# A change to a kernel

A Trainium2 kernel in raw Bass. Each change is traced through the code before it is run; then its result is given, and at the end why.

## The inputs

From the reference program:

~~~python
D_MODEL = 2048
BATCH = 1
SEQ = 512
DEPTH = 1
D_MIX = D_MODEL
SSM_WIDTH = D_MIX // 2
SSM_GROUP = 16
SSM_GROUPS = SSM_WIDTH // SSM_GROUP
SSM_STATE = 64
SSM_CHUNK = 128
DIFF_WIDTH = D_MIX // 4
DIFF_HEADS = 4
DIFF_HEAD_DIM = DIFF_WIDTH // (2 * DIFF_HEADS)
DIFF_V_DIM = 2 * DIFF_HEAD_DIM
XATTN_WIDTH = D_MIX - SSM_WIDTH - DIFF_WIDTH
XATTN_HEADS = 4
XATTN_HEAD_DIM = XATTN_WIDTH // XATTN_HEADS
MEM_TOKENS = 256
ROPE_THETA = 10000.0
Q_BLOCK = 128
NORM_EPS = 1e-6
MASK_VALUE = -1e30
_first_inputs = first_inputs
_narrow_inputs = first_inputs
DEPTH_2 = 2
CTX_LEN = 256
GRID_W = 64
D_MIX_2 = D_MODEL
HEAD_DIM = 128
ATTN_W = D_MIX_2 // 2
N_HEADS = ATTN_W // HEAD_DIM
N_KV_HEADS = 2
GQA_GROUP = N_HEADS // N_KV_HEADS
KV_W = N_KV_HEADS * HEAD_DIM
POOL_W = D_MIX_2 // 4
POOL_WINDOWS = (2, 4, 8, 16)
POOL_GROUPS = len(POOL_WINDOWS)
POOL_GC = POOL_W // POOL_GROUPS
FOURIER_W = D_MIX_2 - ATTN_W - POOL_W
FOURIER_GROUPS = 4
OFF_Q = 0
OFF_K = OFF_Q + ATTN_W
def setup_inputs(seed=0):
    out = dict(first_inputs(seed))
    for name, value in second_inputs(seed + 1).items():
        if name != "x":
            out[name + "_2"] = value
    return out
def setup_inputs(seed=0):
    import zlib
    import numpy as np
    out = dict(_drawn_inputs(seed))
    spreads = {}
    factors = {'b_glu': 4.925,
     'c_2': 8.0,
     'ctx_2': 8.0,
     'c_ctx_2': 8.0,
     'ada_w_2': 8.0,
     'ada_b_2': 53.067,
     'norm_g_2': 8.0,
     'w_in_2': 8.0,
     'q_norm_g_2': 64.0,
     'k_norm_g_2': 64.0,
     'pool_w_2': 8.0,
     'pool_scale_2': 8.0,
     'fourier_w_2': 8.0,
     'w_out_2': 8.0,
     'final_norm_g_2': 7.946}
    for name, (base, spread) in spreads.items():
        noise = np.random.default_rng([zlib.crc32(name.encode()), seed]).standard_normal(out[name].shape)
        drawn = base * np.exp(spread * noise) if base else spread * noise
        out[name] = __import__('jax').numpy.asarray(drawn.astype(out[name].dtype))
    for name, factor in factors.items():
        out[name] = (out[name] * factor).astype(out[name].dtype)
    return out
~~~

## The kernel

This version passes the check below. Parts that the changes do not touch are left out, as marked.

~~~python
import math
from contextlib import ExitStack
import numpy as np
import concourse.bass as bass
from concourse import mybir
F32 = mybir.dt.float32
F32R = mybir.dt.float32r
I32 = mybir.dt.int32
ALU = mybir.AluOpType
ACT = mybir.ActivationFunctionType
AX = mybir.AxisListType
P = 128
D = 2048
KC = D // P
T = 512
CT = 256
W = T + CT
TB = T // P
IN1 = 5120 // P
IN2 = 4608 // P
# ... lines 21 to 26 left out
LAYERS = 2
HEADS2, KV2 = 8, 2
# ... lines 29 to 39 left out
        self.h, self.base = handle, CREDIT
    def at(self, n):
        return self.base + n
class Steps:
    def __init__(self, eng, count):
        self.eng, self.count = eng, count
        self.n = count.base
        self.steps = 0
        self.sem, self.now = count.h, self.n
    def step(self):
        self.n = self.n + 1
        self.steps += 1
        self.sem, self.now = self.count.h, self.n
        return self.sem
    def tell(self, count, n):
        self.sem, self.now = count.h, count.at(n)
        return self.sem
# ... lines 57 to 69 left out
        self.sem, self.now = self.count.h, self.n
    def end(self):
        self.count.base = self.n
def first(i):
    return isinstance(i, int) and i == 0
def row(ap, n):
    if isinstance(n, int):
        return ap[n]
    return ap[bass.ds(n, 1)].rearrange("a p n -> (a p) n")
def program(nc, cp, const, rope2, cn_sn, cs, invcnt, pos, x_in, mem_in, ctx_in, w_in, w_mem, w_glu,
            w_out, w_in2, w_out2, ada_w, ssm_b, ssm_c, pool_w, four_w, out):
    ctx = ExitStack()
    with ctx:
        def sb(name, shape, dt=F32):
            return ctx.enter_context(nc.sbuf_tensor(name, shape, dt))
        counts = []
        def count(name):
            counts.append(Count(ctx.enter_context(nc.semaphore(name))))
            return counts[-1]
        def dram(name, shape):
            return nc.dram_tensor(name, shape, F32, kind="Internal").ap()
        h_hi = sb("h_hi", [P, KC, W], F32R)
        h_lo = sb("h_lo", [P, KC, W], F32R)
        w_hi = sb("w_hi", [P, 2, D], F32R)
        w_lo = sb("w_lo", [P, 2, D], F32R)
        raw = sb("raw", [P, 4, D])
        xw = sb("xw", [P, KC * W])
        ident = sb("ident_sb", [P, P])
# ... lines 98 to 101 left out
        wide = sb("wide", [P, 3 * W])
# ... lines 103 to 106 left out
        stat = sb("stat", [P, 32])
# ... lines 108 to 110 left out
        psum = [ctx.enter_context(nc.psum_tensor(f"ps{i}", [P, 1024], F32)) for i in range(4)]
        def bank(i):
            return psum[i // 2][:, (i % 2) * 512:(i % 2 + 1) * 512]
# ... lines 114 to 116 left out
        proj2 = dram("proj2", [IN2, P, W])
        resid = dram("resid", [KC, P, W])
        mixd = dram("mixd", [8, P, W])
# ... lines 120 to 124 left out
        loaded = [count(f"loaded{i}") for i in range(8)]
        stored = [count(f"stored{i}") for i in range(4)]
# ... lines 127 to 131 left out
        staged = count("staged")
        va, vp, vv = count("steps_act"), count("steps_pool"), count("steps_vec")
# ... lines 134 to 141 left out
        s_ready, neg_max, exp_done, p_ready, t_ready, t_out, o_ready, o_read = (
# ... lines 143 to 145 left out
        (rope_in, mix_in, sq_done, sums_done, root_done, qn_done, rot_done, rot_read, q_done, up_in, uf_in, cnt_in,
         pgate_in, fgate_in, pool_st, four_st, chan_done, y_copied, four_done, pooled, pool_done, p_tanh, f_tanh,
         pool_out, four_out, resid_in, resid_out, mixd_in, mixd_hi, mixd_lo) = (count(n) for n in (
             "rope_in", "mix_in", "sq_done", "sums_done", "root_done", "qn_done", "rot_done", "rot_read", "q_done",
             "up_in", "uf_in", "cnt_in", "pgate_in", "fgate_in", "pool_st", "four_st", "chan_done", "y_copied",
             "four_done", "pooled", "pool_done", "p_tanh", "f_tanh", "pool_out", "four_out", "resid_in", "resid_out",
# ... lines 152 to 157 stand in the diff
        tanh_g, silu_done = count("tanh_g"), count("silu_done")
        sq_added, s_act, s_vec, ssm_out, e_done, cz_done = (count(n) for n in (
            "sq_added", "s_act", "s_vec", "ssm_out", "e_done", "cz_done"))
        turn_in, turn_out = count("turn_in"), count("turn_out")
        half_used, half_hi, half_lo, quarter_lo = (count(n) for n in ("half_used", "half_hi", "half_lo", "quarter_lo"))
        row_sums, sums_read, inverted = count("row_sums"), count("sums_read"), count("inverted")
        m1, m2, m3, m4, m5, m6 = (count(f"stage{i}") for i in range(1, 7))
        def linear(iters, wslot, nk, h0, segs, per_slot=1, store=None, act_out=None, vec_out=None,
# ... lines 166 to 172 left out
            def accs(par):
                return [bank(2 * par + q)[:, 0:b - a] for q, (a, b) in enumerate(segs)]
            def stage(par):
# ... lines 176 to 284 left out
                    def _(pool):
                        side.gpsimd(pool)
# ... lines 287 to 325 left out
        def prime(sp, wslot):
            for n in range(4):
                sp.dma_start(raw[:, n, :], wslot(n)).then_inc(raw_full[n].h, 16)
# ... lines 329 to 699 left out
            def take(size):
                at[0] += size
                return xw[:, at[0] - size:at[0]]
# ... lines 703 to 1029 left out
            def end(self):
                for c in range(8):
                    loaded[c].base += 48
                for m in (m1, m2, m3, m4, m5, m6, tanh_g, silu_done):
                    m.base += 8
        def glu():
# ... lines 1036 to 1155 left out
            m3.base += 8
            m4.base += 16
            m5.base += 2
            mix_in.base += 48
# ... lines 1160 to 1184 stand in the diff
            mx, nm, sm, rs = ([stat[:, 4 * q + z:4 * q + z + 1] for q in range(2)] for z in range(4))
            scale = float(P) ** -0.5
            nkv = heads // group
            cuts = [(0, T)] + ([(T, W)] if qcols > T else [])
            with nc.Block() as block:
                @block.sync
                def _(sp):
                    for i in range(heads):
# ... lines 1193 to 1214 stand in the diff
                def _(pe):
                    def values(kv):
                        pe.wait_ge(loaded[4].h, loaded[4].at(16 * (kv + 1)))
                        pe.wait_ge(sums_read.h, sums_read.at(kv * group))
                        for c in range(nch):
                            ins = pe.transpose(t_ps[:, c * P:(c + 1) * P], v_t[:, c * P:(c + 1) * P], ident[:])
                        ins.then_inc(m3.h, 1)
                    def scores(g):
                        i, u_ = divmod(g, nu)
                        kv = i // group
                        q0, k0, nk = units[u_]
# ... lines 1226 to 1237 left out
                    for i in range(heads):
                        kv = i // group
# ... lines 1240 to 1266 left out
                def _(pool):
                    for g in range(total):
                        u_ = g % nu
                        pool.wait_ge(inverted.h, inverted.at(g + 1))
                        pool.wait_ge(row_sums.h, row_sums.at(g // nu))
                        q0 = units[u_][0]
                        pool.tensor_tensor(diag[:, q0:q0 + P], ident[:], rs[g % 2].to_broadcast([P, P]), ALU.mult).then_inc(p_ready.h, 1)
                @block.scalar
                def _(act):
                    def v_out(kv):
                        act.wait_ge(m3.h, m3.at(kv + 1))
                        act.wait_ge(o_ready.h, o_ready.at(kv * group))
                        act.activation(v_sb.rearrange("p c d -> p (c d)"), t_ps[:, 0:nkeys], ACT.Copy).then_inc(m4.h, 1)
                    def exp(g):
                        nk = units[g % nu][2]
                        act.wait_ge(neg_max.h, neg_max.at(g + 1))
                        act.wait_ge(t_ready.h, t_ready.at(g - 1))
                        act.wait_ge(inverted.h, inverted.at(g - 1))
                        act.activation(p_sb[g % 2][:, 0:nk], s_ps[g % 2][:, 0:nk], ACT.Exp, bias=nm[g % 2],
                                       scale=scale, accum_out=sm[g % 2]).then_inc(exp_done.h, 1)
# ... lines 1287 to 1289 left out
                    for i in range(heads):
                        for u_ in range(nu):
                            g = nu * i + u_
                            if g + 2 < total:
# ... lines 1294 to 1306 stand in the diff
                        act.activation(h_hi[:, chunk0 + i, 0:qcols], res, ACT.Copy).then_inc(m6.h, 1)
                @block.vector
                def _(dve):
                    st = Steps(dve, vv)
                    def peak(g):
                        nk = units[g % nu][2]
                        dve.wait_ge(s_ready.h, s_ready.at(g + 1))
                        dve.tensor_reduce(mx[g % 2], s_ps[g % 2][:, 0:nk], AX.X, ALU.max).then_inc(st.step(), 1)
                        dve.wait_ge(st.sem, st.now)
                        dve.tensor_scalar(nm[g % 2], mx[g % 2], -scale, None, ALU.mult).then_inc(st.tell(neg_max, g + 1), 1)
                    def low(i):
                        dve.wait_ge(m6.h, m6.at(i + 1))
                        dve.tensor_tensor(h_lo[:, chunk0 + i, 0:qcols], res, h_hi[:, chunk0 + i, 0:qcols].bitcast(F32),
                                          ALU.subtract).then_inc(st.step(), 1)
                        dve.wait_ge(st.sem, st.now)
                    peak(0)
                    peak(1)
                    for i in range(heads):
                        for u_ in range(nu):
                            g = nu * i + u_
                            q0, k0, nk = units[u_]
                            dve.wait_ge(exp_done.h, exp_done.at(g + 1))
                            dve.wait_ge(p_ready.h, p_ready.at(g - 1))
                            dve.reciprocal(rs[g % 2], sm[g % 2]).then_inc(inverted.h, 1)
                            dve.wait_ge(t_ready.h, t_ready.at(g + 1))
                            if u_ == 0:
                                dve.wait_ge(o_ready.h, o_ready.at(i))
                            dve.tensor_copy(pt[:, k0 // P:(k0 + nk) // P, q0:q0 + P],
                                            t_ps[:, 0:nk].rearrange("p (c q) -> p c q", q=P)).then_inc(t_out.h, 1)
                            if g + 2 < total:
                                peak(g + 2)
                        dve.wait_ge(m1.h, m1.at(i + 1))
                        dve.scalar_tensor_tensor(th, th, 1.0, g_sb, ALU.add, ALU.mult).then_inc(st.tell(m2, i + 1), 1)
# ... lines 1340 to 1349 stand in the diff
                        dve.wait_ge(o_ready.h, o_ready.at(i + 1))
                        dve.scalar_tensor_tensor(res, o_ps[:, 0:qcols], 0.5, th, ALU.mult, ALU.mult).then_inc(m5.h, 1)
                    low(heads - 1)
                    st.end()
# ... lines 1354 to 1358 left out
            loaded[5].base += 16 * heads
            for s in (s_ready, neg_max, exp_done, inverted, p_ready, t_ready, t_out):
                s.base += total
            for s in (o_ready, row_sums, sums_read, m1, m2, m5, m6):
# ... lines 1363 to 1372 stand in the diff
            o_sb = [raw1[:, (3 + h) * T:(4 + h) * T] for h in range(4)]
            at = [0]
            def take(size):
                at[0] += size
                return xw[:, at[0] - size:at[0]]
            q_sb, k_sb, v_t, qr, kr, rq, rk, r2 = (take(T) for _ in range(8))
            v_sb = take(T).rearrange("p (c d) -> p c d", d=P)
            p_sb = [[take(T) for _ in range(2)] for _ in range(2)]
            w_sb = [take(T) for _ in range(2)]
            wt = take(TB * T).rearrange("p (c q) -> p c q", c=TB)
            g_sb, th, sq, rt, res = (take(T) for _ in range(5))
            s_ps = [[bank(0), bank(1)], [bank(2), bank(3)]]
            t_ps, o_ps, r_ps, v_ps = bank(4), bank(5), bank(6), bank(7)
            scale = 64.0 ** -0.5
# ... lines 1387 to 1406 left out
                    def scores(i, b):
                        pe.wait_ge(exp_done.h, exp_done.at(2 * (4 * i + b) - 2))
                        for c in range(2):
                            ins = pe.matmul(s_ps[b % 2][c][:, 0:(b + 1) * P], qr[64 * c:64 * c + 64, b * P:(b + 1) * P],
                                            kr[64 * c:64 * c + 64, 0:(b + 1) * P], start=True, stop=True)
                        ins.then_inc(s_ready.h, 1)
# ... lines 1413 to 1458 left out
                    def turned(i, b):
                        act.wait_ge(t_ready.h, t_ready.at(4 * i + b + 1))
                        if b == 0:
                            act.wait_ge(o_ready.h, o_ready.at(i))
                        act.activation(wt[:, 0:b + 1, b * P:(b + 1) * P],
                                       t_ps[:, 0:(b + 1) * P].rearrange("p (c q) -> p c q", q=P), ACT.Copy).then_inc(t_out.h, 1)
# ... lines 1465 to 1471 left out
                    def v_out(i):
                        act.wait_ge(m3.h, m3.at(i + 1))
                        act.wait_ge(o_ready.h, o_ready.at(i))
                        act.activation(v_sb.rearrange("p c d -> p (c d)"), v_ps, ACT.Copy).then_inc(m4.h, 1)
# ... lines 1476 to 1481 left out
                    def high(i):
                        act.wait_ge(m5.h, m5.at(i + 1))
                        act.activation(h_hi[:, 8 + i, 0:T], res, ACT.Copy).then_inc(m6.h, 1)
# ... lines 1485 to 1511 left out
                    def low(i):
                        pool.wait_ge(m6.h, m6.at(i + 1))
                        pool.tensor_tensor(h_lo[:, 8 + i, 0:T], res, h_hi[:, 8 + i, 0:T].bitcast(F32), ALU.subtract).then_inc(mixd_lo.h, 1)
# ... lines 1515 to 1642 left out
            def end(self):
                for c in (ctx_sq, ctx_added, ctx_scaled, ctx_hi, ctx_low):
                    c.base += KC
                ctx_sum.base += 1
                ctx_root.base += 1
        def out_projection(weights, base, segs, gate_layer, then=None, side=None):
# ... lines 1649 to 1704 left out
        def projections(l):
# ... lines 1706 to 1729 left out
            stage = [xw[:, q * W:(q + 1) * W] for q in range(2)]
            q_next, k_next, v_next = (xw[:, q * W:(q + 1) * W] for q in (13, 14, 15))
            at = [2 * W]
            def take(size):
                at[0] += size
                return xw[:, at[0] - size:at[0]]
# ... lines 1736 to 1739 left out
            q_sb = [take(W) for _ in range(4)]
            sq, root, turned = take(W), take(W), take(T)
# ... lines 1742 to 1745 left out
            sums = [take(pad) for _ in range(2)]
            y_sum, y = take(8 * P), take(12 * P)
# ... lines 1748 to 1753 stand in the diff
            pool_ps, f_lat, f_ctx = psum[2], bank(7), bank(6)[:, 0:CT]
            nch = width // P
            f_scale = [0.5 / math.sqrt(T * P), 0.5 / math.sqrt(CT * P)]
            def accs(n, segs):
                return [bank(2 * n + q)[:, 0:b - a] for q, (a, b) in enumerate(segs)]
# ... lines 1759 to 1764 left out
            with nc.Block() as block:
                @block.sync
                def _(sp):
# ... lines 1768 to 1783 left out
                    for iters, n0, segs, kind in parts:
# ... lines 1785 to 1831 left out
                        def mix_turn(c):
# ... lines 1833 to 1857 left out
                            else:
# ... lines 1859 to 1864 left out
                                sp.dma_start(f_gate[:, 0:width], proj2[24 + g][:, 0:width]).then_inc(fgate_in.h, 16)
                        turns(st, iters, body, kind)
                        before = segs
                    for n in (34, 35):
                        sp.wait_ge(staged.h, staged.at(n + 1))
                        sp.dma_start(proj2[n][:, 0:width], stage[n % 2][:, 0:width]).then_inc(stored[n % 2].h, 16)
                    sp.wait_ge(pool_st.h, pool_st.at(64))
                    sp.wait_ge(four_st.h, four_st.at(64))
                @block.scalar
                def _(act):
                    st = Steps(act, va)
# ... lines 1876 to 1884 stand in the diff
                    act.activation(rms, bank(4), ACT.Sqrt, bias=lam[:, 7:8], scale=1.0 / D).then_inc(rms_ready.h, 1)
                    if l:
                        act.wait_ge(sum_ready.h, sum_ready.at(2))
                        act.activation(rms_c, sums_c, ACT.Sqrt, bias=lam[:, 7:8], scale=1.0 / D).then_inc(rms_ready.h, 1)
                    else:
# ... lines 1890 to 1894 left out
                        act.activation(rms, sum_ps, ACT.Sqrt, bias=lam[:, 7:8], scale=1.0 / D).then_inc(rms_ready.h, 1)
# ... lines 1896 to 1961 left out
                def _(dve):
# ... lines 1963 to 1973 left out
                    def low(k):
                        if not low_on_pool(k):
                            dve.wait_ge(hi_ready.h, hi_ready.at(k + 1))
                            dve.scalar_tensor_tensor(h_lo[:, k, 0:T], xk[:, k, 0:T], shift_at(k), h_hi[:, k, 0:T].bitcast(F32),
                                                     ALU.add, ALU.subtract).then_inc(low_ready_v.h, 1)
# ... lines 1979 to 1995 left out
                    dve.tensor_tensor(w_lo[:, 1, :], raw[:, 3, :], w_hi[:, 1, :].bitcast(F32), ALU.subtract).then_inc(lo_done.h, 1)
                    if l:
# ... lines 1998 to 2003 stand in the diff
                                n = n0 + 4 * i + j
                                dve.wait_ge(hi_done.h, hi_done.at(n + 1))
                                dve.tensor_tensor(w_lo[:, j % 2, :], raw[:, j, :], w_hi[:, j % 2, :].bitcast(F32),
                                                  ALU.subtract).then_inc(lo_done.h, 1)
                                if kind == "ctx":
                                    for k in range(4 * j, 4 * j + 4):
# ... lines 2010 to 2015 stand in the diff
                                    mix_turn(4 * i + j - 2)
                        def qk_turn(i, j, s):
# ... lines 2018 to 2056 left out
                        def mix_turn(c):
# ... lines 2058 to 2097 left out
                            else:
# ... lines 2099 to 2104 left out
                                dve.scalar_tensor_tensor(pt_, pool_ps[:, 0:width], col("pool_scale", 4 * l + g), pt_,
                                                         ALU.mult, ALU.mult).then_inc(st.tell(pool_out, g + 1), 1)
                                dve.wait_ge(f_tanh.h, f_tanh.at(g + 1))
                                dve.scalar_tensor_tensor(ft_, ft_, 1.0, f_gate[:, 0:width], ALU.add, ALU.mult).then_inc(st.step(), 1)
# ... lines 2109 to 2112 left out
                                    dve.scalar_tensor_tensor(th_, f_ctx.rearrange("p (z a) -> p a z", z=2), f_scale[1], th_,
                                                             ALU.mult, ALU.mult).then_inc(st.step(), 1)
                                th_ = f_th[:, 0:T].rearrange("p (a r) -> p a r", r=4)
# ... lines 2116 to 2121 stand in the diff
                def _(pool):
                    pool.wait_ge(hi_done.h, hi_done.at(2))
                    pool.tensor_tensor(w_lo[:, 1, :], raw[:, 1, :], w_hi[:, 1, :].bitcast(F32), ALU.subtract).then_inc(lo_done.h, 1)
# ... lines 2125 to 2276 left out
            for q in range(2):
                stored[q].base += 16 * IN2 // 2
            for q in range(4):
                q_in[q].base += 48
# ... lines 2281 to 2287 stand in the diff
            with nc.Block() as block:
                @block.tensor
                def _(pe):
                    pe.matmul(bank(0), ones[:], acc_sq[:, 0:T], start=True, stop=False)
                    pe.matmul(bank(0), ones[:], tmp[:, 0:T], start=False, stop=True).then_inc(m3.h, 1)
                @block.scalar
                def _(act):
                    act.wait_ge(m3.h, m3.at(1))
                    act.activation(tmp[:, 0:T], bank(0), ACT.Sqrt, bias=lam[:, 7:8], scale=1.0 / D).then_inc(m4.h, 1)
# ... lines 2297 to 2307 left out
                def _(sp):
                    for q in range(4):
                        sp.wait_ge(m1.h, m1.at(4 * q + 4))
                        sp.dma_start(out[:, 4 * q:4 * q + 4, :], xk[:, 4 * q:4 * q + 4, 0:T]).then_inc(m2.h, 16)
                    sp.wait_ge(m2.h, m2.at(64))
# ... lines 2313 to 2315 left out
        linear(2, lambda n: row(w_mem, n), KC, 0, [(T, W)], store=lambda n: row(mkv, n), primed=True, side=prep,
               then=lambda n: w_glu[n])
# ... lines 2318 to 2324 left out
        def first_layer(j):
            return row(w_in2, j) if j < 2 else x_in[:, 4 * (j - 2):4 * (j - 1), :].rearrange("p k n -> p (k n)")
        out_projection(w_out, 0, [(0, T)], None, then=first_layer, side=ctx_side)
        ctx_side.end()
        both = [(0, T), (T, W)]
# ... lines 2330 to 2346 stand in the diff
    return np.asarray(a, np.float32).reshape(n, P).T
def _blocks(w):
# ... lines 2349 to 2353 left out
def _constants():
    f = np.float32
    ident = np.eye(P, dtype=f)
# ... lines 2357 to 2396 left out
    parts = {
        "norm_pre": _cols(v["norm_pre"][0], 16), "norm_post": _cols(v["norm_post"][0], 16),
        "norm_mem": _cols(v["norm_mem"][0], 16),
        "norm_g": np.concatenate([_cols(v["norm_g_2"][l], 16) for l in range(2)], 1),
        "final": _cols(v["final_norm_g_2"], 16),
        "qk_gain": np.concatenate([np.concatenate([np.repeat(v["q_norm_g_2"][l][:, None], 8, 1),
# ... lines 2403 to 2453 left out
~~~

## The check

Each version is built for the chip and then run in the instruction-level simulator with its race detector on. The run must end, and the outputs must be finite and agree with the reference within bounds. A version can fail by a data race, a semaphore race, a deadlock, NaN or inf, wrong values, a read of memory that it has not written, or a refusal by the build. The simulator fills memory that was never written with NaN and refuses most reads of bytes that still belong to an earlier tile.

## Change 1, to the kernel above

~~~diff
--- before.py
+++ after.py
@@ -152,6 +152,8 @@
              "mixd_in", "mixd_hi", "mixd_lo"))
         low_ready, low_ready_v = count("low_ready"), count("low_ready_v")
         odd_copied, shifted = count("odd_copied"), count("shifted")
+        t_ready_b, t_out_b, pt_hi_a, pt_hi_b, v_high, v_split, res_done, res_hi, res_lo, gate_tanh = (count(n) for n in (
+            "t_ready_b", "t_out_b", "pt_hi_a", "pt_hi_b", "v_high", "v_split", "res_done", "res_hi", "res_lo", "gate_tanh"))
         row_out = [count(f"row_out{i}") for i in range(4)]
         ctx_sq, ctx_added, ctx_sum, ctx_root, ctx_scaled, ctx_hi, ctx_low = (count(n) for n in (
             "ctx_sq", "ctx_added", "ctx_sum", "ctx_root", "ctx_scaled", "ctx_hi", "ctx_low"))
@@ -1160,25 +1162,20 @@
             chan_done.base += 2
             y_copied.base += 2
             four_st.base += 32
-        def attention(heads, group, units, nkeys, qcols, q_src, k_src, v_src, g_src, chunk0, then, mixed=False):
+        def attention(heads, group, units, nkeys, qcols, q_src, k_src, v_src, g_src, chunk0, then):
             nch = nkeys // P
             at = [0]
             def take(size):
                 at[0] += size
                 return xw[:, at[0] - size:at[0]]
-            th, res, g_sb = take(W if mixed else qcols)[:, 0:qcols], take(W if mixed else qcols)[:, 0:qcols], take(qcols)
-            if mixed:
-                q_sb, k_sb, v_t = ([xw[:, q * W:q * W + n]] for q, n in ((13, qcols), (14, nkeys), (15, nkeys)))
-                v_t = v_t[0]
-            else:
-                q_sb, k_sb, v_t = [take(qcols)], [take(nkeys)], take(nkeys)
+            th, res, g_sb = take(qcols), take(qcols), take(qcols)
+            q_sb, k_sb, v_t = [take(qcols)], [take(nkeys)], take(nkeys)
             q_sb += [wide[:, 0:qcols]]
             k_sb += [wide[:, W:W + nkeys]]
             diag = wide[:, 2 * W:2 * W + qcols]
             v_sb = take(nkeys).rearrange("p (c d) -> p c d", d=P)
             p_sb = [take(nkeys) for _ in range(2)]
             pt = take(nch * qcols).rearrange("p (c q) -> p c q", c=nch)
-            mix_sb = take(qcols) if mixed else None
             s_ps, t_ps, o_ps = [psum[0], psum[1]], psum[2], psum[3]
             nu = len(units)
             total = nu * heads
@@ -1193,22 +1190,15 @@
                         kv = i // group
                         if i > 1:
                             sp.wait_ge(s_ready.h, s_ready.at(nu * (i - 1)))
-                        if i or not mixed:
-                            sp.dma_start(q_sb[i % 2], q_src(i)).then_inc(loaded[i % 2].h, 16)
-                        if i % group == 0 and (i or not mixed):
+                        sp.dma_start(q_sb[i % 2], q_src(i)).then_inc(loaded[i % 2].h, 16)
+                        if i % group == 0:
                             if kv > 1:
                                 sp.wait_ge(s_ready.h, s_ready.at(nu * group * (kv - 1)))
                             sp.dma_start(k_sb[kv % 2], k_src(kv)).then_inc(loaded[2 + kv % 2].h, 16)
                             sp.wait_ge(m3.h, m3.at(kv))
                             sp.dma_start(v_t, v_src(kv)).then_inc(loaded[4].h, 16)
-                        if mixed and i == 1:
-                            for q in range(2):
-                                sp.wait_ge(stored[q].h, stored[q].at(0))
                         sp.wait_ge(m2.h, m2.at(i))
                         sp.dma_start(g_sb, g_src(i)).then_inc(loaded[5].h, 16)
-                        if mixed:
-                            sp.wait_ge(mixd_lo.h, mixd_lo.at(i))
-                            sp.dma_start(mix_sb, mixd[i][:, 0:qcols]).then_inc(mixd_in.h, 16)
                         if i == 0:
                             prime(sp, then)
                 @block.tensor
@@ -1294,13 +1284,7 @@
                                 exp(g + 2)
                         act.wait_ge(loaded[5].h, loaded[5].at(16 * (i + 1)))
                         act.wait_ge(m5.h, m5.at(i))
-                        if mixed and i == 0:
-                            for q in range(2):
-                                act.wait_ge(stored[q].h, stored[q].at(0))
                         act.activation(th, g_sb, ACT.Tanh, scale=0.5).then_inc(m1.h, 1)
-                        if mixed:
-                            act.wait_ge(mixd_in.h, mixd_in.at(16 * (i + 1)))
-                            act.activation(h_hi[:, 8 + i, 0:qcols], mix_sb, ACT.Copy).then_inc(mixd_hi.h, 1)
                         if (i + 1) % group == 0 and i + 1 < heads:
                             v_out(i // group + 1)
                         act.wait_ge(m5.h, m5.at(i + 1))
@@ -1340,10 +1324,6 @@
                         dve.wait_ge(st.sem, st.now)
                         dve.wait_ge(row_sums.h, row_sums.at(i + 1))
                         dve.tensor_tensor(th, th, t_ps[:, 0:qcols], ALU.mult).then_inc(st.tell(sums_read, i + 1), 1)
-                        if mixed:
-                            dve.wait_ge(mixd_hi.h, mixd_hi.at(i + 1))
-                            dve.tensor_tensor(h_lo[:, 8 + i, 0:qcols], mix_sb, h_hi[:, 8 + i, 0:qcols].bitcast(F32),
-                                              ALU.subtract).then_inc(mixd_lo.h, 1)
                         if i:
                             low(i - 1)
                         dve.wait_ge(st.sem, st.now)
@@ -1363,10 +1343,243 @@
                 s.base += heads
             m3.base += nkv
             m4.base += nkv
-            if mixed:
-                mixd_in.base += 16 * heads
-                mixd_hi.base += heads
-                mixd_lo.base += heads
+        def layer_attention(l, then):
+            width = T if l == LAYERS - 1 else W
+            group = HEADS2 // KV2
+            latent = [(b * P, 0, W) for b in range(TB)]
+            units = latent if width == T else latent[0:2] + [(T, T, CT), (T + P, T, CT)] + latent[2:4]
+            nu = len(units)
+            pairs = nu // 2
+            total = nu * HEADS2
+            scale = float(P) ** -0.5
+            def at_w(q):
+                return xw[:, q * W:(q + 1) * W]
+            q_sb, k_sb, v_t = [at_w(13), wide[:, 0:W]], [at_w(14), wide[:, W:2 * W]], [at_w(15), at_w(10)]
+            g_sb, p_sb, mix_sb = [at_w(5), at_w(6)], [at_w(q) for q in (7, 8, 9)], at_w(11)
+            hi_flat, lo_flat = (w[:].rearrange("p a n -> p (a n)") for w in (w_hi, w_lo))
+            pt_hi, pt_lo = ([w[:, q * 2 * W:(q + 1) * 2 * W].rearrange("p (c n) -> p c n", c=6) for q in range(2)]
+                            for w in (hi_flat, lo_flat))
+            v_hi, v_lo = (w[:, 4 * W:5 * W].rearrange("p (c d) -> p c d", d=P) for w in (hi_flat, lo_flat))
+            s_ps, t_a, t_b = [psum[0], psum[1]], bank(4), bank(5)[:, 0:CT]
+            o_ps = [bank(6)[:, 0:CT], bank(7)[:, 0:CT]]
+            v_ps = [bank(q)[:, CT:2 * CT] for q in (5, 6, 7)]
+            ring = 4
+            mx, nm, sm, rs = ([stat[:, 4 * z + q:4 * z + q + 1] for q in range(ring)] for z in range(4))
+            v_unit = nu * (group - 1) + 2
+            def of(g):
+                return (g // nu,) + units[g % nu]
+            def wide_ahead(g):
+                return sum(of(m)[3] == W for m in range(g))
+            with nc.Block() as block:
+                @block.sync
+                def _(sp):
+                    for i in range(HEADS2):
+                        if i:
+                            if i > 1:
+                                sp.wait_ge(s_ready.h, s_ready.at(nu * (i - 1)))
+                            sp.dma_start(q_sb[i % 2][:, 0:width], proj2[i][:, 0:width]).then_inc(loaded[i % 2].h, 16)
+                        if i == 1:
+                            sp.dma_start(k_sb[1], proj2[9]).then_inc(loaded[3].h, 16)
+                            sp.wait_ge(m3.h, m3.at(1))
+                            sp.dma_start(v_t[1], proj2[11]).then_inc(loaded[4].h, 16)
+                        if i == HEADS2 - 2:
+                            for q in range(2):
+                                sp.wait_ge(stored[q].h, stored[q].at(0))
+                        if i > 1:
+                            sp.wait_ge(res_lo.h, res_lo.at(pairs * (i - 1)))
+                        sp.dma_start(g_sb[i % 2][:, 0:width], proj2[28 + i][:, 0:width]).then_inc(loaded[5 + i % 2].h, 16)
+                        sp.wait_ge(mixd_lo.h, mixd_lo.at(i))
+                        sp.dma_start(mix_sb[:, 0:width], mixd[i][:, 0:width]).then_inc(mixd_in.h, 16)
+                        if i == 0:
+                            prime(sp, then)
+                @block.tensor
+                def _(pe):
+                    def scores(g):
+                        i, q0, k0, nk = of(g)
+                        kv = i // group
+                        if g % nu == 0:
+                            pe.wait_ge(loaded[i % 2].h, loaded[i % 2].at(16 * (i // 2 + 1)))
+                            pe.wait_ge(loaded[2 + kv].h, loaded[2 + kv].at(16))
+                        pe.wait_ge(exp_done.h, exp_done.at(g - 1))
+                        for a in range(0, nk, T):
+                            b = min(nk, a + T)
+                            ins = pe.matmul(s_ps[g % 2][:, a:b], q_sb[i % 2][:, q0:q0 + P], k_sb[kv][:, k0 + a:k0 + b],
+                                            start=True, stop=True)
+                        ins.then_inc(s_ready.h, 1)
+                    def values(kv):
+                        pe.wait_ge(loaded[4].h, loaded[4].at(16 * (kv + 1)))
+                        for c in range(6):
+                            ins = pe.transpose(v_ps[c // 2][:, (c % 2) * P:(c % 2 + 1) * P], v_t[kv][:, c * P:(c + 1) * P], ident[:])
+                        ins.then_inc(m3.h, 1)
+                    def turned(g):
+                        nk = of(g)[3]
+                        pe.wait_ge(p_ready.h, p_ready.at(g + 1))
+                        pe.wait_ge(t_out.h, t_out.at(g))
+                        p_ = p_sb[g % 3]
+                        for c in range(min(4, nk // P)):
+                            ins = pe.transpose(t_a[:, c * P:(c + 1) * P], p_[:, c * P:(c + 1) * P], ident[:])
+                        ins.then_inc(t_ready.h, 1)
+                        if nk == W:
+                            pe.wait_ge(t_out_b.h, t_out_b.at(wide_ahead(g)))
+                            for c in range(4, 6):
+                                ins = pe.transpose(t_b[:, (c - 4) * P:(c - 3) * P], p_[:, c * P:(c + 1) * P], ident[:])
+                            ins.then_inc(t_ready_b.h, 1)
+                    def weighted(pr):
+                        i, q0, k0, nk = of(2 * pr + 1)
+                        pe.wait_ge(v_split.h, v_split.at(i // group + 1))
+                        pe.wait_ge(t_out.h, t_out.at(2 * pr + 2))
+                        pe.wait_ge(t_out_b.h, t_out_b.at(wide_ahead(2 * pr + 2)))
+                        pe.wait_ge(res_done.h, res_done.at(pr - 1))
+                        nch = nk // P
+                        for c in range(nch):
+                            vc = k0 // P + c
+                            x_hi, x_lo = pt_hi[pr % 2][:, c, :], pt_lo[pr % 2][:, c, :]
+                            pe.matmul(o_ps[pr % 2], v_hi[:, vc, :], x_hi, start=c == 0, stop=False)
+                            pe.matmul(o_ps[pr % 2], v_hi[:, vc, :], x_lo, start=False, stop=False)
+                            ins = pe.matmul(o_ps[pr % 2], v_lo[:, vc, :], x_hi, start=False, stop=c == nch - 1)
+                        ins.then_inc(o_ready.h, 1)
+                    scores(0)
+                    scores(1)
+                    values(0)
+                    for g in range(total):
+                        if g + 2 < total:
+                            scores(g + 2)
+                        turned(g)
+                        if g and g % 2 == 0:
+                            weighted(g // 2 - 1)
+                        if g == v_unit:
+                            values(1)
+                    weighted(total // 2 - 1)
+                @block.gpsimd
+                def _(pool):
+                    def mixed(i):
+                        pool.wait_ge(mixd_hi.h, mixd_hi.at(i + 1))
+                        pool.tensor_tensor(h_lo[:, 8 + i, 0:width], mix_sb[:, 0:width], h_hi[:, 8 + i, 0:width].bitcast(F32),
+                                           ALU.subtract).then_inc(mixd_lo.h, 1)
+                    def low(pr):
+                        i, q0, k0, nk = of(2 * pr)
+                        pool.wait_ge(res_hi.h, res_hi.at(pr + 1))
+                        pool.tensor_tensor(h_lo[:, i, q0:q0 + CT], g_sb[i % 2][:, q0:q0 + CT], h_hi[:, i, q0:q0 + CT].bitcast(F32),
+                                           ALU.subtract).then_inc(res_lo.h, 1)
+                    for g in range(total):
+                        p_ = p_sb[g % 3][:, 0:of(g)[3]]
+                        pool.wait_ge(inverted.h, inverted.at(g + 1))
+                        pool.tensor_scalar(p_, p_, rs[g % ring], None, ALU.mult).then_inc(p_ready.h, 1)
+                        if g % 2 and g > 4:
+                            low((g - 5) // 2)
+                        if g % nu == 2:
+                            mixed(g // nu)
+                    low(total // 2 - 2)
+                    low(total // 2 - 1)
+                @block.scalar
+                def _(act):
+                    def exp(g):
+                        nk = of(g)[3]
+                        act.wait_ge(neg_max.h, neg_max.at(g + 1))
+                        act.wait_ge(t_ready.h, t_ready.at(g - 2))
+                        act.wait_ge(t_ready_b.h, t_ready_b.at(wide_ahead(g - 2)))
+                        act.activation(p_sb[g % 3][:, 0:nk], s_ps[g % 2][:, 0:nk], ACT.Exp, bias=nm[g % ring],
+                                       scale=scale, accum_out=sm[g % ring]).then_inc(exp_done.h, 1)
+                    def v_out(kv):
+                        act.wait_ge(m3.h, m3.at(kv + 1))
+                        act.wait_ge(o_ready.h, o_ready.at(kv * group * pairs))
+                        for q in range(3):
+                            ins = act.activation(v_hi[:, 2 * q:2 * q + 2, :], v_ps[q].rearrange("p (c d) -> p c d", d=P), ACT.Copy)
+                        ins.then_inc(v_high.h, 1)
+                    def high(g):
+                        nk = of(g)[3]
+                        pr, o = g // 2, (g % 2) * P
+                        act.wait_ge(t_ready.h, t_ready.at(g + 1))
+                        if g % 2 == 0:
+                            act.wait_ge(o_ready.h, o_ready.at(pr - 1))
+                        na = min(4, nk // P)
+                        act.activation(pt_hi[pr % 2][:, 0:na, o:o + P], t_a[:, 0:na * P].rearrange("p (c q) -> p c q", q=P),
+                                       ACT.Copy).then_inc(pt_hi_a.h, 1)
+                        if nk == W:
+                            act.wait_ge(t_ready_b.h, t_ready_b.at(wide_ahead(g + 1)))
+                            act.activation(pt_hi[pr % 2][:, 4:6, o:o + P], t_b.rearrange("p (c q) -> p c q", q=P),
+                                           ACT.Copy).then_inc(pt_hi_b.h, 1)
+                    def result_high(pr):
+                        i, q0, k0, nk = of(2 * pr)
+                        act.wait_ge(res_done.h, res_done.at(pr + 1))
+                        act.activation(h_hi[:, i, q0:q0 + CT], g_sb[i % 2][:, q0:q0 + CT], ACT.Copy).then_inc(res_hi.h, 1)
+                    def mixed(i):
+                        act.wait_ge(mixd_in.h, mixd_in.at(16 * (i + 1)))
+                        act.activation(h_hi[:, 8 + i, 0:width], mix_sb[:, 0:width], ACT.Copy).then_inc(mixd_hi.h, 1)
+                    exp(0)
+                    exp(1)
+                    v_out(0)
+                    for g in range(total):
+                        high(g)
+                        if g + 2 < total:
+                            exp(g + 2)
+                        if g == nu * group:
+                            v_out(1)
+                        if g % nu == 2:
+                            mixed(g // nu)
+                        if g % 2 and g > 2:
+                            result_high((g - 3) // 2)
+                    result_high(total // 2 - 1)
+                @block.vector
+                def _(dve):
+                    st = Steps(dve, vv)
+                    def peak(g):
+                        nk = of(g)[3]
+                        dve.wait_ge(s_ready.h, s_ready.at(g + 1))
+                        dve.tensor_reduce(mx[g % ring], s_ps[g % 2][:, 0:nk], AX.X, ALU.max).then_inc(st.step(), 1)
+                        dve.wait_ge(st.sem, st.now)
+                        dve.tensor_scalar(nm[g % ring], mx[g % ring], -scale, None, ALU.mult).then_inc(st.tell(neg_max, g + 1), 1)
+                    def invert(g):
+                        dve.wait_ge(exp_done.h, exp_done.at(g + 1))
+                        dve.wait_ge(p_ready.h, p_ready.at(g - 3))
+                        dve.reciprocal(rs[g % ring], sm[g % ring]).then_inc(inverted.h, 1)
+                    def v_low(kv):
+                        dve.wait_ge(v_high.h, v_high.at(kv + 1))
+                        for q in range(3):
+                            ins = dve.tensor_tensor(v_lo[:, 2 * q:2 * q + 2, :], v_ps[q].rearrange("p (c d) -> p c d", d=P),
+                                                    v_hi[:, 2 * q:2 * q + 2, :].bitcast(F32), ALU.subtract)
+                            ins.then_inc(v_split.h if q == 2 else st.step(), 1)
+                    def low(g):
+                        nk = of(g)[3]
+                        pr, o = g // 2, (g % 2) * P
+                        na = min(4, nk // P)
+                        dve.wait_ge(pt_hi_a.h, pt_hi_a.at(g + 1))
+                        dve.tensor_tensor(pt_lo[pr % 2][:, 0:na, o:o + P], t_a[:, 0:na * P].rearrange("p (c q) -> p c q", q=P),
+                                          pt_hi[pr % 2][:, 0:na, o:o + P].bitcast(F32), ALU.subtract).then_inc(t_out.h, 1)
+                        if nk == W:
+                            dve.wait_ge(pt_hi_b.h, pt_hi_b.at(wide_ahead(g + 1)))
+                            dve.tensor_tensor(pt_lo[pr % 2][:, 4:6, o:o + P], t_b.rearrange("p (c q) -> p c q", q=P),
+                                              pt_hi[pr % 2][:, 4:6, o:o + P].bitcast(F32), ALU.subtract).then_inc(t_out_b.h, 1)
+                    def result(pr):
+                        i, q0, k0, nk = of(2 * pr)
+                        dve.wait_ge(loaded[5 + i % 2].h, loaded[5 + i % 2].at(16 * (i // 2 + 1)))
+                        dve.wait_ge(o_ready.h, o_ready.at(pr + 1))
+                        x = g_sb[i % 2][:, q0:q0 + CT]
+                        dve.scalar_tensor_tensor(x, o_ps[pr % 2], 0.5, x, ALU.mult, ALU.mult).then_inc(res_done.h, 1)
+                    peak(0)
+                    peak(1)
+                    invert(0)
+                    invert(1)
+                    v_low(0)
+                    for g in range(total):
+                        if g + 2 < total:
+                            peak(g + 2)
+                        low(g)
+                        if g + 2 < total:
+                            invert(g + 2)
+                        if g == nu * group:
+                            v_low(1)
+                        if g % 2 and g > 2:
+                            result((g - 3) // 2)
+                    result(total // 2 - 1)
+                    st.end()
+            for s, v in ((loaded[0], 64), (loaded[1], 64), (loaded[2], 16), (loaded[3], 16), (loaded[4], 32), (loaded[5], 64),
+                         (loaded[6], 64), (mixd_in, 16 * HEADS2), (mixd_hi, HEADS2), (mixd_lo, HEADS2), (s_ready, total),
+                         (neg_max, total), (exp_done, total), (inverted, total), (p_ready, total), (t_ready, total), (t_out, total),
+                         (pt_hi_a, total), (t_ready_b, wide_ahead(total)), (t_out_b, wide_ahead(total)),
+                         (pt_hi_b, wide_ahead(total)), (v_high, 2), (v_split, 2), (m3, 2), (o_ready, total // 2),
+                         (res_done, total // 2), (res_hi, total // 2), (res_lo, total // 2)):
+                s.base += v
         def diff_attention():
             cos1, sin1 = wide[:, 0:T], wide[:, T:2 * T]
             mask_sb = raw1[:, 2 * T:2 * T + P]
@@ -1748,6 +1961,7 @@
             up, uf = take(pad), take(W)
             cnt, f_gate, f_th = (wide[:, q * W:(q + 1) * W] for q in range(3))
             p_gate = cnt
+            gates = 28
             p_th = [sums[g % 2] for g in range(4)]
             pl = [sums[1 - g % 2] for g in range(4)]
             stat_ps, rot_ps = psum[2], bank(6)
@@ -1876,9 +2090,11 @@
                     def read_out(n, par, segs_):
                         act.wait_ge(w_used.h, w_used.at(n + 1))
                         act.wait_ge(stored[par].h, stored[par].at(8 * (n - par)))
+                        gate = isinstance(n, int) and n >= gates
                         for a_, (a, b) in zip(accs(par, segs_), segs_):
-                            ins = act.activation(stage[par][:, a:b], a_, ACT.Copy)
-                        ins.then_inc(staged.h, 1)
+                            ins = act.activation(stage[par][:, a:b], a_, ACT.Tanh, scale=0.5) if gate else \
+                                act.activation(stage[par][:, a:b], a_, ACT.Copy)
+                        ins.then_inc(gate_tanh.h if gate else staged.h, 1)
                     act.wait_ge(raw_full[1].h, raw_full[1].at(16))
                     act.activation(w_hi[:, 1, :], raw[:, 1, :], ACT.Copy).then_inc(hi_done.h, 1)
                     act.wait_ge(sum_ready.h, sum_ready.at(1))
@@ -1998,6 +2214,13 @@
                         dve.wait_ge(rms_ready.h, rms_ready.at(2))
                         dve.reciprocal(inv_c, rms_c).then_inc(st.step(), 1)
                         dve.wait_ge(st.sem, st.now)
+                    def gate_out(n):
+                        par, w_ = n % 2, parts[-1][2]
+                        dve.wait_ge(gate_tanh.h, gate_tanh.at(n - gates + 1))
+                        for q, (a_, (a, b)) in enumerate(zip(accs(par, w_), w_)):
+                            t_ = stage[par][:, a:b]
+                            ins = dve.scalar_tensor_tensor(t_, t_, 1.0, a_, ALU.add, ALU.mult)
+                            ins.then_inc(staged.h if q == len(w_) - 1 else st.step(), 1)
                     for iters, n0, segs, kind in parts:
                         def body(i):
                             for j in range(4):
@@ -2010,6 +2233,8 @@
                                         context_scaled(dve, k, xk[:, k, T:W], inv_c, l)
                                     for k in range(4 * j, 4 * j + 4):
                                         context_low(dve, k, xk[:, k, T:W], l)
+                                if kind == "mix" and n > gates:
+                                    gate_out(n - 1)
                                 if kind == "qk":
                                     qk_turn(i, j, 4 * i + j)
                                 if kind == "mix":
@@ -2116,6 +2341,7 @@
                                 dve.scalar_tensor_tensor(th_, f_lat.rearrange("p (r a) -> p a r", r=4), f_scale[0], th_,
                                                          ALU.mult, ALU.mult).then_inc(st.tell(four_out, g + 1), 1)
                         turns(st, iters, body, kind, 5 if kind == "qk" else 0)
+                    gate_out(IN2 - 1)
                     dve.wait_ge(st.sem, st.now)
                     st.end()
                 @block.gpsimd
@@ -2281,7 +2507,7 @@
                 q_out[q].base += 48 if q < 2 else 32
             for s, v in ((rope_in, 32), (mix_in, 64), (sq_done, 12), (sums_done, 12), (root_done, 11), (qn_done, 11),
                          (rot_done, 11), (rot_read, 10), (q_done, 10), (up_in, 64 * len(tok)), (uf_in, 64), (cnt_in, 64),
-                         (pgate_in, 64), (fgate_in, 64), (pool_st, 64), (four_st, 64), (chan_done, 4), (odd_copied, 4), (y_copied, 4),
+                         (pgate_in, 64), (fgate_in, 64), (gate_tanh, IN2 - gates), (pool_st, 64), (four_st, 64), (chan_done, 4), (odd_copied, 4), (y_copied, 4),
                          (four_done, 4), (pooled, 4), (pool_done, 4), (p_tanh, 4), (f_tanh, 4), (pool_out, 4), (four_out, 4)):
                 s.base += v
         def final_norm():
@@ -2330,17 +2556,7 @@
         for l in range(LAYERS):
             last = l == LAYERS - 1
             projections(l)
-            units = [(b * P, 0, W) for b in range(TB)]
-            if not last:
-                units[0:0] = [(T, T, CT)]
-                units[5:5] = [(T + P, T, CT)]
-            width = T if last else W
-            def gate(h):
-                return row(proj2, h + 28)[:, 0:width]
-            def query(h):
-                return row(proj2, h)[:, 0:width]
-            attention(HEADS2, HEADS2 // KV2, units, W, width, query, lambda kv: proj2[8 + kv], lambda kv: proj2[10 + kv],
-                      gate, 0, lambda n: row(w_out2, n + 16 * l), mixed=True)
+            layer_attention(l, lambda n: row(w_out2, n + 16 * l))
             out_projection(w_out2, 16 * l, [(0, T)] if last else both, l, then=None if last else lambda n: row(w_in2, n + IN2))
         final_norm()
 def _cols(a, n):
~~~

### Trace

1. The diff, in order.
- Ten semaphores are added.
- `attention` loses `mixed` and its waits, loads and buffers. It now takes `th, res, g_sb, q_sb, k_sb, v_t` from xw in sequence.
- `layer_attention` is new. It uses xw slots 5-11 and 13-15, `wide`, and w_hi/w_lo as `pt_*` and `v_*`. Its PSUM is banks 0-3 for scores, 4 for `t_a`, low halves of 5, 6, 7 for `t_b` and `o_ps`, and high halves of 5, 6, 7 for `v_ps`. It also uses 16 stat columns.
- `projections` gets `gates = 28`. `read_out` writes tanh for n >= 28 and increments `gate_tanh`; `gate_out` on the Vector engine finishes the row and increments `staged`.
- The base of `gate_tanh` grows by `IN2 - gates`. The caller changes.

2. Gate rows. For n=28, ScalarE writes tanh(acc/2) and raises `gate_tanh` to 1. Vector `gate_out(28)`, run at n=29, waits for 1 and forms (tanh+1)*acc with one PSUM input. It increments `staged` only on the last segment. Rows 28-34 come from the loop, and 35 from the final `gate_out(IN2 - 1)`: eight in all, equal to 36-28. Do two engines raise `staged` in an unordered way? ScalarE's increment for 27 precedes its tanh of 28, which `gate_tanh.at(1)` orders before Vector's increment. The PE wait that frees an accumulator is left out, as is the definition of `parts`.

3. Rows in flight at entry. `read_out(34)` waits `stored[0].at(272)`, so even rows through 32 have landed; `read_out(35)` does the same for odd rows through 33. Head 0 reads rows 28 and mixd[0], and the block end waits `pool_st` and `four_st`. Rows 34 and 35 are read at i=6, 7, behind `stored[q].at(0)`. The stage slots, xw 0 and 1, are not written by the new block, so removing the ScalarE wait costs nothing.

4. Sizes. `hi_flat` has 4096 elements. `pt_hi` takes 0..3071 and `v_hi` 3072..3839. Both fit. Stat columns run 0..15 of 32.

5. Rings. `scores(g)` rewrites s_ps[g%2] after `exp_done.at(g - 1)`, that is exp 0..g-2. `exp(g)` rewrites p_sb[g%3] after `t_ready.at(g - 2)` and the matching `t_ready_b`, that is turned(g-3). `invert(g)` waits for `p_ready.at(g - 3)`, which covers Pool's use of the same rs column at g-4. `high(g)` for even g waits for `o_ready.at(pr - 1)`, covering weighted(pr-2). `weighted(pr)` waits for `res_done.at(pr - 1)`. All agree by value.

6. Head loads. At i=2, q waits `s_ready.at(6)`, g waits `res_lo.at(3)`, and mix waits `mixd_lo.at(2)`. Pool reaches low(2) at g=9 and mixed(1) at g=8. Head 2's g is first needed by result(6) at g=15. For nu=4, i=2 needs low(1), Pool g=7, while ScalarE wants mix at g=10. No cycle appears.

7. Does ScalarE block Vector? ScalarE's result_high(pr) at g=2pr+3 waits for result(pr), which follows Vector's invert(2pr+5). That needs exp(2pr+5), issued by ScalarE just before result_high. `v_out(1)` at g=24 waits `o_ready.at(12)`, from weighted(11) at PE g=24; that needs t_out 24 and res_done 10, both reached. The tails also balance: 24 results for total 48, with Pool's loop ending at low(21) and then low(22), low(23). There is no deadlock.

8. Values and layout. The pairs (0,128), (512,640), (256,384) are contiguous, so `q0:q0 + CT` is right. P is scaled by 1/sum before the split, and 0.5*o*(1+tanh)*g equals the old product. `wide_ahead(total)` is 32 for layer 0 and 32 for layer 1, equal to the increments. `loaded[0]` takes four loads, 64, including the early one. These totals agree.

9. PSUM written bits. `start=c == 0` on bank 6 or 7 clears bits over the whole bank, including the `v_ps` half, but not data. The `v_ps` data is only read by ScalarE and Vector, so it survives weighted(10) and weighted(11).

10. Shared banks, values(1) against result. At layer 0, g=20, PE runs weighted(9) then values(1), writing banks 5, 6, 7. Result(9) reads bank 7 after low(21), which needs turned(21), issued after values(1): ordered. Result(8) reads bank 6 at Vector g=19, after low(19) and invert(21). PE's waits at g=20 include t_out 20, reached at low(19), and res_done 8, results 0..7 only; none of the others covers result(8). So result(8) is not ordered before the transposes into `v_ps[1]`, the high half of bank 6. The bytes are disjoint, but the bank and quadrants are the same.

11. Shared bank 5 at the start, layer 0. PE issues `values(0)`, which raises m3, then turned(0). Its wide branch writes `t_b`, the low half of bank 5, behind `p_ready.at(1)`, t_out 0 and t_out_b 0. p_ready 1 needs only inverted 1 and exp(0). Meanwhile ScalarE does exp(1) then `v_out(0)`, reading `v_ps[0]` in the high half of bank 5. Vector does invert(1) then `v_low(0)`, reading the same half. Does any wait put v_low(0) or v_out(0) before the `t_b` transposes? `v_split` is awaited only in `weighted`, first at g=2. So PE writes bank 5 while ScalarE or Vector may read it, and the two paths start from exp(0) and exp(1), close in time.

12. Later places. At g=24, v_out(1) starts on o_ready 12 and turned(25) writes `t_b` with no wait on v_high or v_split. In layer 1, v_unit is 14, a wide unit, so values(1) writes bank 5 while high(14) may read `t_b` there. In layer 0 unit 20 is narrow, which avoids only that one meeting.

13. The Trainium skill's PSUM page says that two engines on one bank and 32-partition quadrant at once raise a collision, even at disjoint columns, and that guarding must be by bank and not by address. All these accesses span 128 partitions, so no quadrant separates them.

14. Weighing. The semaphore counts, slot reuse, arithmetic and progress all close on the printed lines. The fault met first is step 11: `t_b` written by turned(0) against the reads of `v_ps[0]` in bank 5, with steps 10 and 12 after it. Bytes never overlap, so the outcome rests on the bank being the unit of conflict. The forecast is a PSUM bank conflict, with a pass the next likeliest result.

Verdict before the run: it fails with a data race (chance of passing: 42 in 100).

### Result

The version failed with a data race.

~~~text
PsumBankConflict: PSUM bank conflict (core 0): PE WRITE(ps2) and the earlier DVE READ(ps2) both use PSUM bank 5, partitions 0-31, and nothing orders them: the earlier instruction is DVE instruction #1376 and engine PE is only synchronized with DVE instructions through #1374.
Prior Instruction I-17145 : DVE TensorTensor wait:S[v_high]>=5 out=[dt.float32r@w_lo_set+3072:[[4096, 128], [1, 256]]] in=[dt.float32@ps2_set+768:[[1024, 128], [1, 256]], dt.float32@w_hi_set+3072:[[4096, 128], [1, 256]]] op=AluOpType.subtract  update:S[steps_vec]++1
Current Instruction I-15596 :  PE Matmult wait:S[t_out_b]>=4 out=[dt.float32@ps2_set+512:[[1024, 128], [1, 128]]] in=[dt.float32@ident_sb_set:[[128, 128], [1, 128]], dt.float32@xw_set+5888:[[12288, 128], [1, 128]]] start_tensor_calc=True stop_tensor_calc=True is_transpose=True tile_size=(128, 128) tile_position=(0, 0) 
~~~

## Trying a fix

Step 11 found it. The PE matmult at `ps2` +512 is the `t_b` transpose of `turned(0)`, with `t_out_b>=4`; the prior DVE read, #1376 with `v_high>=5`, is the first third of `v_low(0)`. Both use bank 5. Steps 10 and 12 need the same guard by bank.

~~~diff
--- before.py
+++ after.py
@@ -1366,5 +1366,5 @@
             ring = 4
             mx, nm, sm, rs = ([stat[:, 4 * z + q:4 * z + q + 1] for q in range(ring)] for z in range(4))
-            v_unit = nu * (group - 1) + 2
+            v_unit = nu * group + 1
             def of(g):
                 return (g // nu,) + units[g % nu]
@@ -1409,7 +1409,10 @@
                     def values(kv):
                         pe.wait_ge(loaded[4].h, loaded[4].at(16 * (kv + 1)))
+                        pe.wait_ge(t_out_b.h, t_out_b.at(wide_ahead(kv * (v_unit + 1))))
+                        pe.wait_ge(res_done.h, res_done.at(kv * group * pairs))
                         for c in range(6):
                             ins = pe.transpose(v_ps[c // 2][:, (c % 2) * P:(c % 2 + 1) * P], v_t[kv][:, c * P:(c + 1) * P], ident[:])
                         ins.then_inc(m3.h, 1)
+                        pe.wait_ge(v_split.h, v_split.at(kv + 1))
                     def turned(g):
                         nk = of(g)[3]
@@ -1514,5 +1517,5 @@
                         if g + 2 < total:
                             exp(g + 2)
-                        if g == nu * group:
+                        if g == v_unit:
                             v_out(1)
                         if g % nu == 2:
@@ -1568,8 +1571,8 @@
                         if g + 2 < total:
                             invert(g + 2)
-                        if g == nu * group:
-                            v_low(1)
                         if g % 2 and g > 2:
                             result((g - 3) // 2)
+                        if g == v_unit:
+                            v_low(1)
                     result(total // 2 - 1)
                     st.end()
~~~

`values` now begins after every earlier read of banks 5, 6 and 7 and holds PE until `v_low` ends. The new risk is a deadlock. At unit 25 of layer 0, result(11) needs weighted(11), issued at 24, and precedes `v_low(1)`; invert(27) needs scores(27), issued before `values(1)`. Unit 17 of layer 1 closes likewise with result(7). A pass is likely, though a fault after this block may have been hidden. Chance of passing: 77 in 100.

The patched version passed the check.

The run confirms the order at every place in steps 10 to 12, though no hunk was tested alone and the patched version was not run on a chip. The patch cures the fault. It gives up overlap: `values(1)` moves from unit 20 to 25 in layer 0 and from 14 to 17 in layer 1. The wait inside `values` also holds back `scores(2)` and then `scores(28)` in layer 0 and `scores(20)` in layer 1, which use neither bank 5, 6 nor 7.

## Why change 1 failed

The deciding rule is the Trainium skill's PSUM page: engines conflict by bank and quadrant, not by address. It says that such a collision raises an error and that colliding reads mostly return wrong data. On a chip V's low part could come out wrong whenever the two accesses overlap in time (not run).

Before the change V also went through `t_ps`, and `values` waited for `sums_read`. Whichever PE wait stood between `v_out` and the next transposes is in left-out lines.

The trace in hindsight. Step 11 decided it. The named values recount: `o_ready` 12 at g=24, `wide_ahead(total)` 32 in both layers, and the first `v_unit` 20 and 14.

The failing run settles only the Vector read of step 11. ScalarE's `v_out(0)` read, step 10 and step 12 follow from the code, since the check stopped first. The patched version orders them all: PE waits for `res_done` and `t_out_b` before the transposes and for `v_split` after them. Step 2 left the PE accumulator wait and `parts` open because those lines are left out; the patch does not touch them.

To carry over. When a change packs two PSUM tiles into halves of one bank, check that any two accesses by different engines among PE, ScalarE and Vector to that bank, where they share a 32-partition quadrant, are ordered one way or the other, even if one touches only one half and the other only the other half.
